# A change to a kernel

A Trainium2 kernel in Tile. Each change is traced through the code before it is run; then its result is given, and at the end why.

## The inputs

From the reference program:

~~~python
D_MODEL = 2048
BATCH = 1
SEQ = 256
DEPTH = 1
HEAD_DIM = D_MODEL // 16
FOX_HEADS = 6
SWA_HEADS = 6
SWA_KV_HEADS = 2
MEM_HEADS = 4
MEM_LEN = 256
WINDOW = 128
Q_BLOCK = 128
D_FF = 5632
EPS = 1e-6
NEG_INF = -1e30
FOX_W = FOX_HEADS * HEAD_DIM
SWA_Q_W = SWA_HEADS * HEAD_DIM
SWA_KV_W = SWA_KV_HEADS * HEAD_DIM
MEM_W = MEM_HEADS * HEAD_DIM
MIX_WIDTH = FOX_W + SWA_Q_W + MEM_W
IN_SPLITS = [FOX_W, FOX_W, FOX_W, FOX_HEADS, SWA_Q_W, SWA_KV_W, SWA_KV_W, MEM_W]
IN_WIDTH = int(sum(IN_SPLITS))
IN_CUTS = [int(c) for c in np.cumsum(IN_SPLITS)[:-1]]
kernel_name = "hybrid_fox_swa_memory_macaron"
_drawn_inputs = setup_inputs
def setup_inputs(seed: int = 0) -> dict:
    key = jax.random.key(seed)
    ks = jax.random.split(key, 32)
    f32 = jnp.float32
    def w(k, shape, fan_in):
        return jax.random.normal(k, shape, f32) * (fan_in ** -0.5)
    def gain(k, shape):
        return 1.0 + 0.02 * jax.random.normal(k, shape, f32)
    L = DEPTH
    return {
        "x": jax.random.normal(ks[0], (BATCH, SEQ, D_MODEL), f32),
        "mem": jax.random.normal(ks[1], (BATCH, MEM_LEN, D_MODEL), f32),
        "ffn1_norm": gain(ks[2], (L, D_MODEL)),
        "ffn1_gate": w(ks[3], (L, D_MODEL, D_FF), D_MODEL),
        "ffn1_up": w(ks[4], (L, D_MODEL, D_FF), D_MODEL),
        "ffn1_down": w(ks[5], (L, D_FF, D_MODEL), D_FF),
        "mix_norm": gain(ks[6], (L, D_MODEL)),
        "mem_norm": gain(ks[7], (L, D_MODEL)),
        "w_in": w(ks[8], (L, D_MODEL, IN_WIDTH), D_MODEL),
        "forget_bias": jax.random.uniform(ks[9], (L, FOX_HEADS), f32, 1.0, 4.0),
        "w_mem_k": w(ks[10], (L, D_MODEL, MEM_W), D_MODEL),
        "w_mem_v": w(ks[11], (L, D_MODEL, MEM_W), D_MODEL),
        "fox_q_gain": gain(ks[12], (L, HEAD_DIM)),
        "fox_k_gain": gain(ks[13], (L, HEAD_DIM)),
        "swa_q_gain": gain(ks[14], (L, HEAD_DIM)),
        "swa_k_gain": gain(ks[15], (L, HEAD_DIM)),
        "swa_sinks": jax.random.normal(ks[16], (L, SWA_HEADS), f32),
        "mem_q_gain": gain(ks[17], (L, HEAD_DIM)),
        "mem_k_gain": gain(ks[18], (L, HEAD_DIM)),
        "w_out": w(ks[19], (L, MIX_WIDTH, D_MODEL), MIX_WIDTH),
        "ffn2_norm": gain(ks[20], (L, D_MODEL)),
        "ffn2_gate": w(ks[21], (L, D_MODEL, D_FF), D_MODEL),
        "ffn2_up": w(ks[22], (L, D_MODEL, D_FF), D_MODEL),
        "ffn2_down": w(ks[23], (L, D_FF, D_MODEL), D_FF),
    }
def setup_inputs(seed=0):
    import zlib
    import numpy as np
    out = dict(_drawn_inputs(seed))
    spreads = {}
    factors = {'ffn1_norm': 6.214,
     'mix_norm': 6.513,
     'mem_norm': 8.0,
     'fox_q_gain': 8.0,
     'fox_k_gain': 8.0,
     'swa_q_gain': 8.0,
     'swa_k_gain': 8.0,
     'swa_sinks': 103.597,
     'mem_q_gain': 8.0,
     'mem_k_gain': 8.0,
     'ffn2_norm': 7.552}
    for name, (base, spread) in spreads.items():
        noise = np.random.default_rng([zlib.crc32(name.encode()), seed]).standard_normal(out[name].shape)
        drawn = base * np.exp(spread * noise) if base else spread * noise
        out[name] = __import__('jax').numpy.asarray(drawn.astype(out[name].dtype))
    for name, factor in factors.items():
        out[name] = (out[name] * factor).astype(out[name].dtype)
    return out
~~~

## The kernel

This version passes the check below. Parts that the changes do not touch are left out, as marked.

~~~python
# ... lines 1 to 4 stand in the diff
from concourse.masks import make_identity
from concourse._compat import with_exitstack
F32 = mybir.dt.float32
F32R = mybir.dt.float32r
I32 = mybir.dt.int32
AF = mybir.ActivationFunctionType
ALU = mybir.AluOpType
AX = mybir.AxisListType
PSUM = bass.MemoryType.PSUM
P = 128
D = 2048
NK = D // P
SEQ = 256
NT = SEQ // P
DFF = 5632
NF = DFF // P
# ... lines 21 to 23 left out
KB = 2
RSQRT_SEED = float(0x5F3759DF)
FOX_Q, FOX_K, FOX_V, FOX_F = 0, 768, 1536, 2304
SWA_Q, SWA_K, SWA_V, MEM_Q = 2310, 3078, 3334, 3590
# ... lines 28 to 48 stand in the diff
            if self.lane[n] is None and not started:
# ... lines 50 to 63 stand in the diff
    def take(self):
        i, self.asked = self.asked, self.asked + 1
        while self.taken < i or i >= self.n and i - self.n not in self.back:
            yield 1
        self.taken += 1
        return i
    def give(self, i):
        self.back.add(i)
@with_exitstack
def hybrid_layer(ctx, tc, x, mem, ffn1_norm, ffn1_gate, ffn1_up, ffn1_down, mix_norm, mem_norm,
# ... lines 74 to 78 left out
    gate1, up1, down1 = ffn1_gate[0], ffn1_up[0], ffn1_down[0]
    gate2, up2, down2 = ffn2_gate[0], ffn2_up[0], ffn2_down[0]
    w_in, w_mem_k, w_mem_v, w_out = w_in[0], w_mem_k[0], w_mem_v[0], w_out[0]
    cpool = ctx.enter_context(tc.tile_pool(name="const", bufs=1))
    r1 = ctx.enter_context(tc.tile_pool(name="r1", bufs=1))
    wpool = ctx.enter_context(tc.tile_pool(name="w", bufs=2))
    small = ctx.enter_context(tc.tile_pool(name="small", bufs=3))
    shift = ctx.enter_context(tc.tile_pool(name="shift", bufs=1))
    shift.tile([P, 8], F32, name="shift")
    ps = ctx.enter_context(tc.tile_pool(name="ps", bufs=1, space=PSUM))
    dpool = ctx.enter_context(tc.tile_pool(name="scratch", bufs=1, space=bass.MemoryType.DRAM))
    def psum(tag, name):
# ... lines 91 to 98 stand in the diff
    graw1 = junk1[0:NK, 0:P]
    def load_x(queue, k0, nk):
        cols = slice(k0 * P, (k0 + nk) * P)
        queue.dma_start(x_sb[:, :, cols], xv[:, :, cols])
    load_x(nc.sync, 0, 2)
    nc.scalar.dma_start(graw1, ffn1_norm[0].rearrange("(k p) -> k p", p=P))
    load_x(nc.scalar, 2, 2)
    first_w = [wpool.tile([P, KB, 512], F32, tag="raw", bufs=4, name=f"first_w{i}") for i in range(2)]
    for k in range(2 * KB):
        nc.sync.dma_start(first_w[k // KB][:, k % KB, :], gate1[k * P:(k + 1) * P, 0:512])
# ... lines 109 to 116 left out
    for _ in range(10):
# ... lines 118 to 125 left out
    sink6 = cpool.tile([P, 6], F32, name="sink6")
    nsink6 = cpool.tile([P, 6], F32, name="nsink6")
# ... lines 128 to 131 left out
    def constants(tag):
# ... lines 133 to 152 left out
        for i, (base, mult, step) in enumerate(((0, 1, -1), (-1, -1, 1), (0, 1, -1))):
            nc.gpsimd.affine_select(out=dist[:, i * P:(i + 1) * P], in_=dist[:, i * P:(i + 1) * P],
                                    compare_op=ALU.is_ge, fill=1e33, base=base, pattern=[[step, P]],
                                    channel_multiplier=mult)
# ... lines 157 to 159 left out
        yield 1
        nc.vector.tensor_copy(gT[:, NK:NK + NG], gp[:, 0, 0:NG])
# ... lines 162 to 169 stand in the diff
        y = small.tile([P, 16], I32, tag="rs_y", name=f"y_{name}")[:, :n]
        nc.vector.tensor_scalar(out=v, in0=ss, scalar1=inv, scalar2=EPS, op0=ALU.mult, op1=ALU.add)
        nc.vector.tensor_scalar(out=t, in0=v.bitcast(I32), scalar1=1, scalar2=None,
                                op0=ALU.logical_shift_right)
        nc.vector.tensor_scalar(out=y, in0=t, scalar1=-1.0, scalar2=RSQRT_SEED, op0=ALU.mult, op1=ALU.add)
        nc.vector.tensor_scalar(out=v, in0=v, scalar1=-0.5, scalar2=None, op0=ALU.mult)
        yf, tf = y.bitcast(F32), t.bitcast(F32)
        for _ in range(3):
            nc.vector.tensor_tensor(out=tf, in0=yf, in1=yf, op=ALU.mult)
# ... lines 179 to 194 stand in the diff
    def transpose_chunk(xT, src, k0, nk, g0, name, pause=1, hi_dve=False, tag2=None):
        def stages(tag):
            sv, dst = src(), xT()
            tp = psum(tag, f"tp_{name}").rearrange("p a b -> p (a b)").rearrange("p (k s) -> p k s", k=4)
            tv = [tp[:, k, :] for k in range(4)]
            if tag2 and nk > 1:
# ... lines 201 to 208 left out
            for k in range(nk):
                g = gT[:, g0 + k0 + k:g0 + k0 + k + 1]
                if hi_dve:
                    nc.vector.tensor_scalar(out=dst[:, k0 + k, 0, :], in0=tv[k], scalar1=g, scalar2=None,
                                            op0=ALU.mult)
                else:
                    nc.scalar.activation(dst[:, k0 + k, 0, :], tv[k], AF.Copy, scale=g)
                nc.vector.scalar_tensor_tensor(out=dst[:, k0 + k, 1, :], in0=tv[k], scalar=g,
                                               in1=dst[:, k0 + k, 0, :].bitcast(F32), op0=ALU.mult,
# ... lines 218 to 266 stand in the diff
        return rsqrt(tot, NT, 1.0 / D, name)
    def mm_rows(acc, aT, kt, wh, wl, first, last):
        w = wh.shape[-1]
        for t in range(NT):
            hi, lo = aT[:, kt, 0, t * P:(t + 1) * P], aT[:, kt, 1, t * P:(t + 1) * P]
            nc.tensor.matmul(acc[:, t, :w], hi, wh, start=first, stop=False)
            nc.tensor.matmul(acc[:, t, :w], hi, wl, start=False, stop=False)
            nc.tensor.matmul(acc[:, t, :w], lo, wh, start=False, stop=last)
    def project(acc, aT, w, c0, width, kts, nk_all, done, name, before=None):
# ... lines 276 to 295 stand in the diff
                hi, lo = (aT[:, k0 + j, i, t * P:(t + 1) * P] for i in range(2))
                nc.tensor.matmul(acc[:, t, :], hi, wh, start=False, stop=False)
                nc.tensor.matmul(acc[:, t, :], hi, wl, start=False, stop=False)
                nc.tensor.matmul(acc[:, t, :], lo, wh, start=False, stop=j == n - 1)
# ... lines 300 to 316 stand in the diff
        for a, v in ((0, wh), (1, wh), (0, wl)):
            for t in range(NT):
                nc.tensor.matmul(acc[:, t, :], aT[:, 0, a, t * P:(t + 1) * P], v, start=a == 0 and v is wh,
                                 stop=False)
        one = split_one(1)
        x_tiles(2)
        mm_rows(acc, aT, 1, *one, False, False)
# ... lines 324 to 337 stand in the diff
            lanes.tick()
    def ffn(xT, before, first, stats, wg, wu, wd, after, beside, last, name):
        with tc.tile_pool(name=f"h_{name}", bufs=1, reuse_waits="tile") as hpool, \
                tc.tile_pool(name=f"ht_{name}", bufs=2, reuse_waits="tile") as htmp:
            hT = hpool.tile([P, NF, 2, SEQ], F32R, name=f"hT_{name}")
# ... lines 343 to 357 stand in the diff
                if j == 0 and first:
                    project_first(acc, xT, wg, *first, f"{name}g{j}")
                else:
                    project(acc, xT, wg, j * 512, 512, [(0, NK)], NK, 0, f"{name}g{j}",
# ... lines 362 to 364 left out
                g = htmp.tile([P, NT, 512], F32, tag="g", bufs=2, name=f"gs{name}{j}")
# ... lines 366 to 379 left out
            for c in range(4):
# ... lines 381 to 387 left out
                project(acc, hT, wd, c * 512, 512, [(0, NF - ending)], NF, 0, f"{name}d{c}",
                        None if c else before_d)
                if ending:
                    project_end(acc, hT, wd, c * 512, NF - ending, ending, f"{name}d{c}", landed)
                else:
                    for t in range(NT):
                        landed(t, 0, 512)
            if beside:
# ... lines 396 to 407 stand in the diff
            k0, nk = XTRANS[k]
            cut = x_sb[:, :, k0 * P:(k0 + nk) * P]
            tags = ("l1", "l0") if k0 == 1 else ("l0", "l1")
            for _ in transpose_chunk(lambda: x0T, lambda: cut, k0, nk, G_FFN1, f"x0_{k0}", 0, k0 == 0,
# ... lines 412 to 418 stand in the diff
    for c in range(4):
        lanes.run(f"ss0_{c}", sum_stages(ss0, xchunk, c, 4 + c))
    lanes.run("x0T", after_x0T())
    lanes.put("consts", constants, ("x0T",))
    memv = mem.rearrange("(t p) d -> p t d", p=P)
    memTs = []
    def turns_a(htmp, turn_tile):
        yield 10
        lanes.finish("consts")
        memTs.append(r1.tile([P, NK, 2, SEQ], F32R, tag="r1", name="memT"))
        for c in range(4):
            raw = htmp.tile([P, NT, 512], F32, tag="g", bufs=2, name=f"mraw{c}")
# ... lines 431 to 441 stand in the diff
    def after1(c, t, c0, width):
        if t == NT - 1:
            x1_there.add(c)
            square_sums(ss1, xchunk(c), c)
# ... lines 446 to 452 stand in the diff
        rm = row_rstd(ssm, "mem")
        slots = {"q": Slots(1), "s": Slots(2), "turn": Slots(2)}
# ... lines 455 to 465 stand in the diff
            s = small.tile([P, NT, 4], F32, tag="hs", name=f"hs_{name}")
            cols = lambda h: slice(off + h * HD, off + (h + 1) * HD)
# ... lines 468 to 512 stand in the diff
        def turns_x1():
# ... lines 514 to 529 stand in the diff
            slots["turn"].give(i3)
        lanes.run("x1T", turns_x1())
# ... lines 532 to 538 stand in the diff
        qkv = r1.tile([P, 32 * SEQ], F32, tag="r1", name="qkv")
        heads = qkv.rearrange("p (n s) -> p n s", s=SEQ)
        mqT, fqT, fkT = heads[:, 0:4, :], heads[:, 4:10, :], heads[:, 10:16, :]
        sqT, skT = heads[:, 16:22, :], heads[:, 22:24, :]
        fv = heads[:, 24:30, :].rearrange("p n s -> p (n s)").rearrange("p (t w) -> p t w", t=NT)
        sv = heads[:, 30:32, :]
        mixT = mx.tile([P, 16, 2, SEQ], F32R, name="mixT")
# ... lines 546 to 549 left out
        nck = nck_all[0:6, 0, :]
        nck_dram = dpool.tile([6, 3 * P], F32, name="nck_dram")
# ... lines 552 to 562 stand in the diff
        def normalise(part, sm, name):
            ri = small.tile([P, NT, 2], F32, tag="ri", name=f"ri_{name}")
            nc.vector.reciprocal(out=ri, in_=sm)
            for i in range(2):
                for t in range(NT):
                    p = part(i, t)
                    nc.vector.tensor_scalar(out=p, in0=p, scalar1=ri[:, t, i:i + 1], scalar2=None, op0=ALU.mult)
# ... lines 570 to 583 stand in the diff
            nc.tensor.matmul(cp[:, 0, 8:14], tri, lf[:, 1, :], start=False, stop=True)
            nc.tensor.matmul(cp[0:6, 1, 0:3 * P], lf[:, 0, :], tri3, start=True, stop=False)
# ... lines 586 to 589 left out
            nc.vector.tensor_scalar(out=nck, in0=cp[0:6, 1, 0:3 * P], scalar1=-1.0, scalar2=None,
                                    op0=ALU.mult)
# ... lines 592 to 594 left out
            lanes.run("mask", add_mask())
        SEG = (slice(0, P), slice(P, 3 * P))
        pTs, held = {}, {}
# ... lines 598 to 606 stand in the diff
            for i in range(2):
                q, k = qT(h0 + i), kT(h0 + i)
                for t, keys in enumerate((k[:, 0:P], k)):
                    nc.tensor.matmul(sp[:, i, SEG[t]], q[:, t * P:(t + 1) * P], keys, start=True, stop=True)
            if fox:
                s = mx.tile([P, 2, 3 * P], F32, name=f"ss_{name}")
            else:
                held[name], s = yield from take("s", f"ss_{name}")
# ... lines 615 to 621 stand in the diff
                        nc.vector.scalar_tensor_tensor(
                            out=s[:, i, SEG[t]], in0=sp[:, i, SEG[t]], scalar=cq[:, t, h0 + i:h0 + i + 1],
                            in1=nck_all[:, h0 + i, SEG[t]], op0=ALU.add, op1=ALU.add)
                else:
                    slope = 2.0 ** (-8.0 * (h0 + i + 1) / 6)
                    nc.vector.scalar_tensor_tensor(out=s[:, i, :], in0=dist, scalar=-slope,
                                                   in1=sp[:, i, 0:3 * P], op0=ALU.mult, op1=ALU.add)
# ... lines 629 to 631 left out
            if not fox:
                nc.vector.tensor_tensor(out=nm, in0=nm,
                                        in1=nsink6[:, None, h0:h0 + 2].to_broadcast([P, NT, 2]),
# ... lines 635 to 641 stand in the diff
                                            in1=sink6[:, None, h0:h0 + 2].to_broadcast([P, NT, 2]),
                                            op=ALU.add)
                    nc.scalar.activation(es, es, AF.Exp)
                for i in range(2):
# ... lines 646 to 652 stand in the diff
                yield 1
            if not by_pe:
                def rest():
                    yield from probabilities()
                    yield from turn_p(s, f"p_{name}")
                lanes.run(f"p_{name}", rest())
                return
            yield from probabilities()
            pp = psum(tag, f"pt_{name}")
# ... lines 662 to 668 stand in the diff
        def values(tag, h0, v, mix0, name):
            po = psum(tag, f"o_{name}")
            pT = pTs[name]
            for i in range(2):
# ... lines 673 to 679 stand in the diff
        def fox_logits(h0):
            return lambda tag: logits(tag, h0, lambda h: fqT[:, h, :], lambda h: fkT[:, h, :], True,
                                      f"f{h0}", h0 > 0)
        def fox_values(h0):
            return lambda tag: values(tag, h0, lambda h: (fv[:, 0, h * HD:(h + 1) * HD],
                                                          fv[:, 1, h * HD:(h + 1) * HD]), 0, f"f{h0}")
        def swa_logits(h0):
            return lambda tag: logits(tag, h0, lambda h: sqT[:, h, :], lambda h: skT[:, h // 3, :], False,
# ... lines 688 to 695 left out
        def mem_stages(tag, h0):
            name = f"m{h0}"
            sp = psum(tag, f"s_{name}")
            for i in range(2):
                for t in range(NT):
                    nc.tensor.matmul(sp[:, i, t * SEQ:(t + 1) * SEQ], mqT[:, h0 + i, t * P:(t + 1) * P],
                                     mkT[:, h0 + i, :], start=True, stop=True)
            nm = small.tile([P, 2, NT], F32, tag="nmm", name=f"nm_{name}")
# ... lines 704 to 722 stand in the diff
            def stages(tag):
# ... lines 724 to 726 left out
                for i in range(2):
# ... lines 728 to 740 stand in the diff
        acc = chunk(FOX_F, 390, "sqa")
# ... lines 742 to 755 stand in the diff
            lanes.put(f"w{h}", swa_values(h), (f"p_w{h}", "sv"))
        for half, (a, b) in (("a", (0, 3)), ("b", (3, 6))):
# ... lines 758 to 764 stand in the diff
                for h in (2, 4):
# ... lines 766 to 772 stand in the diff
                for h in (2, 4):
                    lanes.put(f"v{h}", fox_values(h), (f"p_f{h}", "fva", "fvb"))
        lanes.finish("w0", "w2", "w4", "m0", "m2")
        early, late = [(6, 10)], [(0, 6)]
# ... lines 777 to 789 stand in the diff
            xc = xchunk(c)
            nc.vector.tensor_tensor(out=xc, in0=acc, in1=xc, op=ALU.add)
            if c < 3:
                lanes.run(f"bT{c}", turn(xchunk(c), f"x2{c}", lambda tmp, c=c: scaled(x2T, tmp, 4 * c, G_FFN2)))
            else:
                lanes.put(f"bT{c}", transpose_chunk(lambda: x2T, lambda: xchunk(3), 12, 4, G_FFN2, "x2_3"))
            lanes.run(f"ss2_{c}", sum_stages(ss2, xchunk, c, 3))
        lanes.finish("bT0", "bT1", "bT2")
# ... lines 798 to 809 left out
_OUTS = [((1, 256, 2048), "float32")]
def kernel(**inputs):
# ... lines 812 to 818 left out
    for name in _INS:
        a = _np.ascontiguousarray(inputs[name])
        arrays[f"in_{name}_dram"] = a
        args.append(nc.dram_tensor(f"in_{name}_dram", a.shape, _mybir.dt.from_np(a.dtype), kind="ExternalInput").ap())
    for i, (shape, dtype) in enumerate(_OUTS):
        dt = _mybir.dt.from_np(_np.dtype(dtype))
        args.append(nc.dram_tensor(f"out_{i}_dram", shape, dt, kind="ExternalOutput").ap())
# ... lines 826 to 828 left out
    got = tuple(r.results[0][f"out_{i}_dram"] for i in range(len(_OUTS)))
    return got[0]
~~~

## The check

Each version is built for the chip and then run in the instruction-level simulator with its race detector on. The run must end, and the outputs must be finite and agree with the reference within bounds. A version can fail by a data race, a semaphore race, a deadlock, NaN or inf, wrong values, a read of memory that it has not written, or a refusal by the build. The simulator fills memory that was never written with NaN and refuses most reads of bytes that still belong to an earlier tile. Tile gives a tile its slot at its first write; tiles of one tag take their slots in the order in which the code first writes them, while other ready work may be reordered; a deadlock over slots is found when the kernel is built. The race detector takes semaphore waits and drains, with what follows from them, as order. Queue order serves between TensorE's matmuls and transposes, except in the row-tile case below; on another engine it does not order a compute instruction's write after an earlier compute instruction's read, whatever the distance. It also counts as data races, when nothing orders them, two engines on one PSUM bank and 32-partition quadrant, reads included; two matmuls from different row tiles of one tiling mode into one bank and quadrant; and two Pool instructions in which different Q7 cores both read or both write the same 16 partitions, the cores being counted from each operand's start partition. A wait on an engine's compute instruction covers its earlier compute instructions. Most reads of SBUF or PSUM bytes last written under another tensor's name are refused, padding included.

## Change 1, to the kernel above

~~~diff
--- before.py
+++ after.py
@@ -1,4 +1,3 @@
-from contextlib import ExitStack
 import concourse.bass as bass
 import concourse.tile as tile
 from concourse import mybir
@@ -28,21 +27,25 @@
 class Lanes:
     def __init__(self):
         self.queue, self.free, self.lane, self.done = [], [], [None, None], set()
+        self.room = [0.0, 0.0]
     def put(self, name, make, needs=()):
         self.queue.append((name, make, needs))
-    def run(self, name, gen):
-        self.free.append([name, gen, 0])
+    def run(self, name, gen, first=False):
+        self.free.insert(0 if first else len(self.free), [name, gen, 0, (0.0, 0.0)])
     def _step(self, item):
         item[2] -= 1
-        if item[2] > 0:
+        if item[2] > 0 or any(cost and room <= 0 for cost, room in zip(item[3], self.room)):
             return True
+        self.room = [room - cost for cost, room in zip(item[3], self.room)]
         try:
-            item[2] = next(item[1])
+            r = next(item[1])
+            item[2], item[3] = (r, (0.0, 0.0)) if isinstance(r, int) else (r[0], r[1:])
             return True
         except StopIteration:
             self.done.add(item[0])
             return False
-    def tick(self):
+    def tick(self, room=(0.0, 0.0)):
+        self.room = [min(a + b, b) for a, b in zip(self.room, room)]
         self.free = [i for i in self.free if self._step(i)]
         started = False
         for n in range(2):
@@ -50,14 +53,14 @@
                 for q in self.queue:
                     if all(d in self.done for d in q[2]):
                         self.queue.remove(q)
-                        self.lane[n] = [q[0], q[1](f"l{n}"), 0]
+                        self.lane[n] = [q[0], q[1](f"l{n}"), 0, (0.0, 0.0)]
                         started = True
                         break
             if self.lane[n] is not None and not self._step(self.lane[n]):
                 self.lane[n] = None
     def finish(self, *names):
         while not all(n in self.done for n in names):
-            self.tick()
+            self.tick((1.2, 1.2))
 class Slots:
     def __init__(self, n):
         self.n, self.asked, self.taken, self.back = n, 0, 0, set()
@@ -91,8 +94,7 @@
         return ps.tile([P, 2, 512], F32, tag=tag, bufs=2 if tag == "acc" else 1, name=name)
     lanes = Lanes()
     XLOAD = {}
-    opening = ExitStack()
-    opening.enter_context(tc.manual_schedule())
+    ctx.enter_context(tc.manual_schedule())
     x_sb = cpool.tile([P, NT, D], F32, name="x_sb")
     xv = x.rearrange("(t p) d -> p t d", p=P)
     junk1 = small.tile([P, 512], F32, tag="junk", bufs=1, name="graw1")
@@ -162,8 +164,7 @@
         for i in (0, 2, 4):
             nc.vector.tensor_scalar(out=gT[:, 64 + i:65 + i], in0=gT[:, 64 + i:65 + i],
                                     scalar1=float(HD) ** -0.5, scalar2=None, op0=ALU.mult)
-        tc.keep_in_program_order(
-            nc.vector.tensor_scalar(out=nsink6, in0=sink6, scalar1=-1.0, scalar2=None, op0=ALU.mult))
+        nc.vector.tensor_scalar(out=nsink6, in0=sink6, scalar1=-1.0, scalar2=None, op0=ALU.mult)
     def rsqrt(ss, n, inv, name):
         v = small.tile([P, 16], F32, tag="rs_v", name=f"v_{name}")[:, :n]
         t = small.tile([P, 16], I32, tag="rs_t", name=f"t_{name}")[:, :n]
@@ -179,16 +180,30 @@
             nc.vector.tensor_tensor(out=tf, in0=tf, in1=v, op=ALU.mult)
             nc.vector.scalar_tensor_tensor(out=yf, in0=tf, scalar=1.5, in1=yf, op0=ALU.add, op1=ALU.mult)
         return yf
-    def load_w(w, k0, nk, c0, width, name):
-        raw = wpool.tile([P, KB, 512], F32, tag="raw", bufs=4, name=f"raw_{name}")
-        hi = wpool.tile([P, KB, 512], F32R, tag="hi", bufs=3, name=f"hi_{name}")
-        lo = wpool.tile([P, KB, 512], F32R, tag="lo", bufs=3, name=f"lo_{name}")
-        r, h, l = (t[:, :nk, :width] for t in (raw, hi, lo))
-        nc.sync.dma_start(
-            r, w[k0 * P:(k0 + nk) * P, c0:c0 + width].rearrange("(k p) c -> p k c", p=P))
-        nc.scalar.copy(h, r)
-        nc.vector.tensor_tensor(out=l, in0=r, in1=h.bitcast(F32), op=ALU.subtract)
+    AHEAD = [1]
+    plan, traced = [], []
+    def plan_w(w, c0, width, k0, n, name):
+        for k in range(k0, k0 + n, KB):
+            plan.append((w, k, c0, width, name))
+    def load_w(w, k0, c0, width, name):
+        raw = wpool.tile([P, KB, 512], F32, tag="raw", bufs=4, name=f"raw_{name}_{k0}")
+        hi = wpool.tile([P, KB, 512], F32R, tag="hi", bufs=3, name=f"hi_{name}_{k0}")
+        lo = wpool.tile([P, KB, 512], F32R, tag="lo", bufs=3, name=f"lo_{name}_{k0}")
+        r, h, l = (t[:, :, :width] for t in (raw, hi, lo))
+        if name in XLOAD and k0 in XLOAD[name]:
+            load_x(nc.sync, *XLOAD[name][k0])
+        nc.sync.dma_start(r, w[k0 * P:(k0 + KB) * P, c0:c0 + width].rearrange("(k p) c -> p k c", p=P))
+        split(h, l, r)
         return h, l
+    def weights(name, k):
+        while plan and len(traced) < 1 + AHEAD[0]:
+            traced.append((plan[0][4], plan[0][1], load_w(*plan.pop(0))))
+        got = traced.pop(0)
+        assert got[:2] == (name, k), (got[:2], name, k)
+        return got[2]
+    def room(width):
+        t = 0.93 * KB * 6 * (width + 32) / 2400
+        return t - 0.17 - 1.03e-3 * KB * width, t - 0.22 - 0.81e-3 * KB * width
     def split(dst_hi, dst_lo, src):
         nc.scalar.copy(dst_hi, src)
         nc.vector.tensor_tensor(out=dst_lo, in0=src, in1=dst_hi.bitcast(F32), op=ALU.subtract)
@@ -218,49 +233,45 @@
                                                op1=ALU.subtract)
             yield 1
         return stages
-    def turn_out(tmp, src, name, wait=2):
+    def turn_out(tmp, src, name):
         nt, nk = src.shape[1], src.shape[2] // P
         n = nk * 32
         tmp = tmp[:, 0:nt * 4 * n]
         for t in range(nt):
-            tc.keep_in_program_order(
-                nc.vector.transpose(
-                    out=tmp.rearrange("p (t b k s) -> p t k b s", b=4, t=nt, s=32)[:, t],
-                    in_=src[:, t, :].rearrange("p (k b f) -> p k b f", b=4, f=32)))
-        yield wait
+            nc.vector.transpose(out=tmp.rearrange("p (t b k s) -> p t k b s", b=4, t=nt, s=32)[:, t],
+                                in_=src[:, t, :].rearrange("p (k b f) -> p k b f", b=4, f=32))
         far = dpool.tile([nt, 4, 32, 4, n], F32, name=f"far_{name}")
         for a in range(4):
-            nc.sync.dma_start(far[:, :, :, a, :].rearrange("t b f n -> f (t b) n"),
-                              tmp[32 * a:32 * a + 32, :].rearrange("f (c n) -> f c n", n=n))
-        yield 2
+            nc.gpsimd.dma_start(far[:, :, :, a, :].rearrange("t b f n -> f (t b) n"),
+                                tmp[32 * a:32 * a + 32, :].rearrange("f (c n) -> f c n", n=n))
         return far
     def turn_in(dst, far):
         nt, n = far.shape[0], far.shape[4]
-        return (dst[:, 0:nt * 4 * n].rearrange("p (t n) -> p t n", t=nt),
-                far.rearrange("t b f a n -> (b f) t (a n)"))
+        nc.gpsimd.dma_start(dst[:, 0:nt * 4 * n].rearrange("p (t n) -> p t n", t=nt),
+                            far.rearrange("t b f a n -> (b f) t (a n)"))
     def turned(dst, nt=NT, nk=4):
         return dst[:, 0:nt * 4 * nk * 32].rearrange("p (c k s) -> p k c s", c=4 * nt, s=32)
     def scaled(xT, raw, k0, g0):
         rv = turned(raw)
         for k in range(4):
+            if k % 2 == 0:
+                yield k // 2, 1.0, 1.0
             g = gT[:, g0 + k0 + k:g0 + k0 + k + 1]
             hi, lo = (xT[:, k0 + k, i, :].rearrange("p (c s) -> p c s", s=32) for i in range(2))
             nc.scalar.activation(hi, rv[:, k], AF.Copy, scale=g)
             nc.vector.scalar_tensor_tensor(out=lo, in0=rv[:, k], scalar=g, in1=hi.bitcast(F32), op0=ALU.mult,
                                            op1=ALU.subtract)
-            if k % 2:
-                yield 1
     def turn_chunk(xT, src, tile, k0, g0, name):
-        far = yield from turn_out(tile(f"out_{name}"), src, name)
+        yield 0, 1.4, 0.0
+        far = turn_out(tile(f"out_{name}"), src, name)
         raw = tile(f"in_{name}")
-        nc.sync.dma_start(*turn_in(raw, far))
-        yield 3
+        turn_in(raw, far)
+        yield 5
         yield from scaled(xT, raw, k0, g0)
     def square_sums(ss, src, c):
         for t in range(NT):
             junk = small.tile([P, 512], F32, tag="junk", bufs=1, name="junk")
-            tc.keep_in_program_order(
-                nc.scalar.activation(junk, src[:, t, :], AF.Square, accum_out=ss[:, t, c:c + 1]))
+            nc.scalar.activation(junk, src[:, t, :], AF.Square, accum_out=ss[:, t, c:c + 1])
     def row_rstd(ss, name):
         tot = small.tile([P, NT], F32, tag="rowtot", name=f"tot_{name}")
         nc.vector.tensor_reduce(out=tot, in_=ss, axis=AX.X, op=ALU.add)
@@ -276,20 +287,19 @@
         for k0, n in kts:
             k = k0
             while k < k0 + n:
-                b = min(KB, k0 + n - k)
                 if before:
                     before(k)
-                wh, wl = load_w(w, k, b, c0, width, f"{name}_{k}")
-                for j in range(b):
+                wh, wl = weights(name, k)
+                for j in range(KB):
                     mm_rows(acc, aT, k + j, wh[:, j, :], wl[:, j, :], done == 0, done == nk_all - 1)
                     done += 1
-                k += b
-                lanes.tick()
+                k += KB
+                lanes.tick(room(width))
         return done
     def project_end(acc, aT, w, c0, k0, n, name, landed):
         tiles = []
         for k in range(k0, k0 + n, KB):
-            wh, wl = load_w(w, k, KB, c0, 512, f"{name}_{k}")
+            wh, wl = weights(name, k)
             tiles += [(wh[:, j, :], wl[:, j, :]) for j in range(KB)]
         for t in range(NT):
             for j, (wh, wl) in enumerate(tiles):
@@ -300,17 +310,13 @@
             for c, width in ((0, 256), (256, 256)) if t else ((0, 512),):
                 landed(t, c, width)
         lanes.tick()
-    def project_first(acc, aT, w, x_tiles, ordered, name):
+    def project_first(acc, aT, w, x_tiles, name):
         pairs = [[wpool.tile([P, KB, 512], F32R, tag=tag, bufs=3, name=f"{tag}_{name}_{2 * i}")
                   for tag in ("hi", "lo")] for i in range(2)]
         def split_one(k):
             h, l = (t[:, k % KB, :] for t in pairs[k // KB])
             split(h, l, first_w[k // KB][:, k % KB, :])
             return h, l
-        def batch(k):
-            if k in XLOAD:
-                load_x(nc.sync, *XLOAD[k])
-            return load_w(w, k, KB, 0, 512, f"{name}_{k}")
         x_tiles(0)
         wh, wl = split_one(0)
         x_tiles(1)
@@ -324,14 +330,14 @@
         lanes.tick()
         two, three = split_one(2), split_one(3)
         mm_rows(acc, aT, 2, *two, False, False)
-        nxt = batch(4)
+        traced.append((name, 4, load_w(*plan.pop(0))))
         x_tiles(4)
         mm_rows(acc, aT, 3, *three, False, False)
         lanes.tick()
         for k in range(4, NK, KB):
-            (wh, wl), nxt = nxt, batch(k + KB) if k + KB < NK else None
-            if k == 6:
-                ordered()
+            if k == 8:
+                AHEAD[0] = 2
+            wh, wl = weights(name, k)
             x_tiles(k + KB)
             for j in range(KB):
                 mm_rows(acc, aT, k + j, wh[:, j, :], wl[:, j, :], False, k + j == NK - 1)
@@ -343,15 +349,16 @@
             def turn_tile(n):
                 return htmp.tile([P, 4 * SEQ], F32, tag="turn", bufs=2, name=f"turn_{n}")
             def transpose_h(j, h):
-                far = yield from turn_out(turn_tile(f"out_{name}{j}"), h, f"{name}{j}")
+                yield 0, 1.4, 0.0
+                far = turn_out(turn_tile(f"out_{name}{j}"), h, f"{name}{j}")
                 raw = turn_tile(f"in_{name}{j}")
-                nc.sync.dma_start(*turn_in(raw, far))
-                yield 3
+                turn_in(raw, far)
+                yield 5
                 for b in (0, 2):
+                    yield b // 2, 0.7, 0.6
                     f = slice(4 * j + b, 4 * j + b + 2)
                     split(*(hT[:, f, i, :].rearrange("p k (c s) -> p k c s", s=32) for i in range(2)),
                           turned(raw)[:, b:b + 2])
-                    yield 1
             rstd = None
             for j in range(DFF // 512):
                 acc = psum("acc", f"g{name}{j}")
@@ -396,12 +403,32 @@
                 lanes.finish("turns_a")
     def xchunk(c):
         return x_sb[:, :, c * 512:(c + 1) * 512]
+    def plan_ffn(wg, wu, wd, name, first):
+        for j in range(DFF // 512):
+            for w, kind in ((wg, "g"), (wu, "u")):
+                k0 = 4 if first and j == 0 and w is wg else 0
+                plan_w(w, j * 512, 512, k0, NK - k0, f"{name}{kind}{j}")
+        for c in range(4):
+            plan_w(wd, c * 512, 512, 0, NF, f"{name}d{c}")
+    W_IN = [(MEM_Q, 512, "mq"), (FOX_F, 390, "sqa"), (SWA_K, 512, "skv"), (SWA_Q + 384, 384, "sqb")]
+    for half, a in (("a", 0), ("b", 384)):
+        W_IN += [(FOX_Q + a, 384, f"fq{half}"), (FOX_K + a, 384, f"fk{half}")]
+    W_IN += [(FOX_V, 384, "fva"), (FOX_V + 384, 384, "fvb")]
+    W_OUT = [(0, 6, 10), (1, 6, 10), (0, 0, 6), (1, 0, 6), (2, 0, 16), (3, 0, 16)]
+    plan_ffn(gate1, up1, down1, "a", True)
+    plan_w(w_mem_k, 0, 512, 0, NK, "mk")
+    plan_w(w_mem_v, 0, 512, 0, NK, "mv")
+    for c0, width, n in W_IN:
+        plan_w(w_in, c0, width, 0, NK, n)
+    for c, k0, n in W_OUT:
+        plan_w(w_out, c * 512, 512, k0, n, f"wo{c}")
+    plan_ffn(gate2, up2, down2, "b", False)
     ss0 = cpool.tile([P, NT, 4], F32, name="ss0")
     ss1 = cpool.tile([P, NT, 4], F32, name="ss1")
     ssm = cpool.tile([P, NT, 4], F32, name="ssm")
     ss2 = cpool.tile([P, NT, 4], F32, name="ss2")
     x0T = r1.tile([P, NK, 2, SEQ], F32R, tag="r1", name="x0T")
-    XLOAD.update({6: (6, 2), 8: (8, 4), 10: (12, 4)})
+    XLOAD["ag0"] = {6: (6, 2), 8: (8, 4), 10: (12, 4)}
     XTRANS = {0: (0, 1), 1: (1, 1), 2: (2, 2), 4: (4, 2), 6: (6, 2), 8: (8, 4), 12: (12, 4)}
     def x_tiles(k):
         if k in XTRANS:
@@ -412,7 +439,7 @@
                                      tags[1])(tags[0]):
                 pass
     def sum_stages(ss, src, c, wait=None):
-        yield 2 + c if wait is None else wait
+        yield (2 + c if wait is None else wait), 0.0, 1.4
         square_sums(ss, src(c), c)
     def after_x0T():
         yield 7
@@ -431,11 +458,13 @@
             nc.sync.dma_start(raw, memv[:, :, c * 512:(c + 1) * 512])
             yield 3
             yield from turn_chunk(memTs[0], raw, turn_tile, 4 * c, G_MEM, f"m{c}")
+            yield 1, 0.0, 1.4
             square_sums(ssm, raw, c)
         for c in range(3):
             while c not in x1_there:
                 yield 1
-            fars.append((yield from turn_out(turn_tile(f"out_x1{c}"), xchunk(c), f"x1{c}")))
+            yield 4, 1.4, 0.0
+            fars.append(turn_out(turn_tile(f"out_x1{c}"), xchunk(c), f"x1{c}"))
     fars, x1_there = [], set()
     def beside_a(htmp, turn_tile):
         lanes.run("turns_a", turns_a(htmp, turn_tile))
@@ -446,7 +475,7 @@
     def stats0():
         lanes.finish(*(f"ss0_{c}" for c in range(4)))
         return row_rstd(ss0, "x0")
-    ffn(x0T, None, (x_tiles, opening.close), stats0, gate1, up1, down1, after1, beside_a, False, "a")
+    ffn(x0T, None, (x_tiles,), stats0, gate1, up1, down1, after1, beside_a, False, "a")
     memT = memTs[0]
     with tc.tile_pool(name="mix", bufs=1, reuse_waits="tile") as mx, \
             tc.tile_pool(name="mixt", bufs=2, reuse_waits="tile") as mt:
@@ -455,11 +484,13 @@
         def take(tag, name):
             i = yield from slots[tag].take()
             return i, mt.tile([P, 4 * SEQ], F32, tag=tag, bufs=slots[tag].n, name=name)
-        def turn(src, name, out):
+        def turn(src, name, out, then=None):
             i, tmp = yield from take("turn", f"turn_{name}")
-            far = yield from turn_out(tmp, src, name, 1)
-            nc.sync.dma_start(*turn_in(tmp, far))
-            yield 3
+            yield 0, 0.17 + 1.05e-3 * src.shape[1] * src.shape[2], 0.0
+            turn_in(tmp, turn_out(tmp, src, name))
+            if then:
+                then()
+            yield 5
             yield from out(tmp)
             slots["turn"].give(i)
         def heads_T(acc, nh, r, gi, dst, name, off=0, by_pe=False):
@@ -468,45 +499,41 @@
             gain = gT[:, G_HEAD + gi:G_HEAD + gi + 1]
             nc.vector.memset(s, 1.0)
             for t in range(NT):
+                yield t, 0.0, 0.56 * nh
                 for h in range(nh):
                     junk = small.tile([P, 512], F32, tag="junk", bufs=1, name="junkh")[:, 0:HD]
                     nc.scalar.activation(junk, acc[:, t, cols(h)], AF.Square, scale=r[:, t:t + 1],
                                          accum_out=s[:, t, h:h + 1])
-                yield 1
+            yield 1, 2.6, 0.0
             rq = rsqrt(s.rearrange("p t h -> p (t h)"), NT * 4, 1.0 / HD, name)
             rq = rq.rearrange("p (t h) -> p t h", t=NT)
             nc.vector.tensor_tensor(out=rq, in0=rq, in1=r[:, :, None].to_broadcast([P, NT, 4]),
                                     op=ALU.mult)
-            yield 2
             iq, q = yield from take("q", f"q_{name}")
+            yield 1, 0.0, 0.31 * 2 * nh
             q = q[:, 0:NT * nh * HD].rearrange("p (t w) -> p t w", t=NT)
             for t in range(NT):
                 for h in range(nh):
                     nc.scalar.activation(q[:, t, h * HD:(h + 1) * HD], acc[:, t, cols(h)], AF.Copy,
                                          scale=rq[:, t, h:h + 1])
-            yield 2
+            if not by_pe:
+                lanes.done.add(f"{name}.acc")
+            yield 1
             if by_pe:
                 tv = acc.rearrange("p a b -> p (a b)")[:, :nh * SEQ].rearrange("p (h s) -> p h s", h=nh)
                 for h in range(nh):
                     for t in range(NT):
                         nc.tensor.transpose(tv[:, h, t * P:(t + 1) * P], q[:, t, h * HD:(h + 1) * HD], ident)
                 slots["q"].give(iq)
-                yield 1
+                yield 1, 0.0, 0.8
                 nc.scalar.activation(dst, tv, AF.Copy, scale=gain)
+                lanes.done.add(f"{name}.acc")
                 return
             def out(tmp):
+                yield 0, 0.0, 0.8
                 nc.scalar.activation(dst.rearrange("p h (c s) -> p h c s", s=32), turned(tmp, NT, nh), AF.Copy,
                                      scale=gain)
-                yield 1
-            i, tmp = yield from take("turn", f"turn_{name}")
-            stages = turn_out(tmp, q, name, 1)
-            yield next(stages)
-            slots["q"].give(iq)
-            far = yield from stages
-            nc.sync.dma_start(*turn_in(tmp, far))
-            yield 3
-            yield from out(tmp)
-            slots["turn"].give(i)
+            yield from turn(q, name, out, lambda: slots["q"].give(iq))
         mkT = mx.tile([P, 4, SEQ], F32, name="mkT")
         mv = mx.tile([P, NT, 512], F32, name="mv")
         x1T = mx.tile([P, NK, 2, SEQ], F32R, name="x1T")
@@ -514,16 +541,18 @@
             raws = []
             for c in range(2):
                 raws.append((yield from take("s", f"in_x1{c}")))
-                nc.sync.dma_start(*turn_in(raws[c][1], fars[c]))
+                turn_in(raws[c][1], fars[c])
             i3, out3 = yield from take("turn", "out_x13")
-            far3 = yield from turn_out(out3, xchunk(3), "x13")
-            nc.sync.dma_start(*turn_in(out3, far3))
+            yield 1, 1.4, 0.0
+            far3 = turn_out(out3, xchunk(3), "x13")
+            turn_in(out3, far3)
+            yield 2
             for c in range(2):
                 yield from scaled(x1T, raws[c][1], 4 * c, G_MIX)
                 slots["s"].give(raws[c][0])
                 if c == 0:
                     i2, raw2 = yield from take("s", "in_x12")
-                    nc.sync.dma_start(*turn_in(raw2, fars[2]))
+                    turn_in(raw2, fars[2])
             yield from scaled(x1T, raw2, 8, G_MIX)
             slots["s"].give(i2)
             yield from scaled(x1T, out3, 12, G_MIX)
@@ -532,7 +561,7 @@
         r1s = row_rstd(ss1, "x1")
         acc = psum("acc", "mk")
         project(acc, memT, w_mem_k, 0, 512, [(0, NK)], NK, 0, "mk")
-        lanes.run("mk", heads_T(acc, 4, rm, 5, mkT, "mk"))
+        lanes.run("mk", heads_T(acc, 4, rm, 5, mkT, "mk"), True)
         acc = psum("acc", "mv")
         project(acc, memT, w_mem_v, 0, 512, [(0, NK)], NK, 0, "mv")
         lanes.finish("mk", "x1T")
@@ -552,11 +581,14 @@
         def rows(acc, r, dst, c0=0):
             for t in range(NT):
                 w = dst.shape[-1]
+                yield 0, 0.0, 0.7
                 nc.scalar.activation(dst[:, t, :], acc[:, t, c0:c0 + w], AF.Copy, scale=r[:, t:t + 1])
-            yield 1
+        held_by = [("mk.acc",), ("mv",)]
         def chunk(c0, width, name):
+            lanes.finish(*held_by[-2])
             acc = psum("acc", name)
             project(acc, x1T, w_in, c0, width, [(0, NK)], NK, 0, name)
+            held_by.append(("sv", "sk.acc") if name == "skv" else (name if name[:2] == "fv" else f"{name}.acc",))
             return acc
         def put_heads(h0, po):
             split(mixT[:, h0:h0 + 2, 0, :], mixT[:, h0:h0 + 2, 1, :], po[:, :, 0:SEQ])
@@ -570,14 +602,14 @@
         def add_mask():
             yield 6
             for h in range(6):
+                yield 1, 0.55, 0.0
                 nc.vector.tensor_tensor(out=nck_all[:, h, :], in0=nck_all[:, h, :], in1=cmask, op=ALU.add)
-                yield 1
         def forget(tag):
             nc.vector.scalar_tensor_tensor(out=lf, in0=z, scalar=-1.0, in1=z, op0=ALU.mult, op1=ALU.min)
             nc.scalar.activation(lf, lf, AF.Exp)
             nc.scalar.activation(lf, lf, AF.Ln, bias=1.0)
             nc.vector.scalar_tensor_tensor(out=lf, in0=z, scalar=0.0, in1=lf, op0=ALU.min, op1=ALU.subtract)
-            yield 3
+            yield 2
             cp = psum(tag, "cps")
             nc.tensor.matmul(cp[:, 0, 0:6], tri, lf[:, 0, :], start=True, stop=True)
             nc.tensor.matmul(cp[:, 0, 8:14], ones, lf[:, 0, :], start=True, stop=False)
@@ -598,9 +630,9 @@
         def turn_p(s, name):
             flat = s.rearrange("p i s -> p (i s)")
             def out(tmp):
+                yield 0, 0.0, 1.0
                 nc.scalar.copy(flat.rearrange("p (k c s) -> p k c s", c=4, s=32),
                                turned(tmp, 1, flat.shape[1] // P))
-                yield 1
             yield from turn(flat[:, None, :], name, out)
         def logits(tag, h0, qT, kT, fox, name, by_pe):
             sp = psum(tag, f"s_{name}")
@@ -615,7 +647,7 @@
                 s = s[:, 0:6 * P].rearrange("p (i s) -> p i s", i=2)
             nm = small.tile([P, NT, 2], F32, tag="nm", name=f"nm_{name}")
             sm = small.tile([P, NT, 2], F32, tag="sm", name=f"sm_{name}")
-            yield 3
+            yield 1, 2.8 if fox else 2.3, 0.0
             for i in range(2):
                 if fox:
                     for t in range(NT):
@@ -635,7 +667,7 @@
                                         op=ALU.min)
             pTs[name] = s
             def probabilities():
-                yield 3
+                yield 1, 0.0, 2.6
                 if not fox:
                     es = small.tile([P, NT, 2], F32, tag="es", name=f"es_{name}")
                     nc.vector.tensor_tensor(out=es, in0=nm,
@@ -646,7 +678,7 @@
                     for t in range(NT):
                         nc.scalar.activation(s[:, i, SEG[t]], s[:, i, SEG[t]], AF.Exp,
                                              bias=nm[:, t, i:i + 1], accum_out=sm[:, t, i:i + 1])
-                yield 3
+                yield 1, 1.5, 0.0
                 if not fox:
                     nc.vector.tensor_tensor(out=sm, in0=sm, in1=es, op=ALU.add)
                 normalise(lambda i, t: s[:, i, SEG[t]], sm, name)
@@ -662,7 +694,7 @@
             for i in range(2):
                 for j in range(3):
                     nc.tensor.transpose(pp[:, i, j * P:(j + 1) * P], s[:, i, j * P:(j + 1) * P], ident)
-            yield 1
+            yield 1, 0.0, 0.85
             nc.scalar.copy(s, pp[:, :, 0:3 * P])
             yield 1
             lanes.done.add(f"p_{name}")
@@ -673,7 +705,7 @@
                 v0, v1 = v(h0 + i)
                 nc.tensor.matmul(po[:, i, 0:SEQ], v0, pT[:, i, 0:SEQ], start=True, stop=False)
                 nc.tensor.matmul(po[:, i, P:SEQ], v1, pT[:, i, SEQ:3 * P], start=False, stop=True)
-            yield 2
+            yield 1, 0.7, 0.6
             put_heads(mix0 + h0, po)
             if name in held:
                 slots["s"].give(held[name])
@@ -704,19 +736,19 @@
             held[name], s = yield from take("s", f"ss_{name}")
             s = pTs[name] = s.rearrange("p (i s) -> p i s", i=2)
             part = lambda i, t: s[:, i, :].rearrange("p (k t s) -> p t k s", k=2, t=NT)[:, t]
-            yield 2
+            yield 1, 1.2, 0.0
             nc.vector.tensor_reduce(out=nm, in_=sp.rearrange("p i (t s) -> p i t s", t=NT), axis=AX.X,
                                     op=ALU.max, negate=True)
             sm = small.tile([P, NT, 2], F32, tag="sm", name=f"sm_{name}")
-            yield 1
+            yield 1, 0.0, 2.8
             for i in range(2):
                 for t in range(NT):
                     nc.scalar.activation(part(i, t), sp[:, i, t * SEQ:(t + 1) * SEQ].rearrange(
                         "p (k s) -> p k s", k=2), AF.Exp, bias=nm[:, i, t:t + 1], accum_out=sm[:, t, i:i + 1])
-            yield 1
             def rest():
+                yield 1, 1.7, 0.0
                 normalise(part, sm, name)
-                yield 3
+                yield 1
                 yield from turn_p(s, f"p_{name}")
             lanes.run(f"p_{name}", rest())
         def mem_values(h0):
@@ -728,13 +760,13 @@
                     for k in range(2):
                         nc.tensor.matmul(po[:, i, 0:SEQ], mv[:, k, (h0 + i) * HD:(h0 + i + 1) * HD],
                                          pT[:, i, k * SEQ:(k + 1) * SEQ], start=k == 0, stop=k == 1)
-                yield 1
+                yield 1, 0.7, 0.6
                 put_heads(12 + h0, po)
                 slots["s"].give(held[name])
             return stages
-        lanes.run("mv", rows(acc, rm, mv))
+        lanes.run("mv", rows(acc, rm, mv), True)
         acc = chunk(MEM_Q, 512, "mq")
-        lanes.run("mq", heads_T(acc, 4, r1s, 4, mqT, "mq"))
+        lanes.run("mq", heads_T(acc, 4, r1s, 4, mqT, "mq"), True)
         for h in (0, 2):
             lanes.put(f"ml{h}", mem_logits(h), ("mk", "mq"))
             lanes.put(f"m{h}", mem_values(h), (f"p_m{h}", "mv"))
@@ -742,14 +774,14 @@
         for t in range(NT):
             nc.vector.scalar_tensor_tensor(out=z[:, t, :], in0=acc[:, t, 0:6], scalar=r1s[:, t:t + 1],
                                            in1=bias6, op0=ALU.mult, op1=ALU.add)
-        lanes.run("sqa", heads_T(acc, 3, r1s, 2, sqT[:, 0:3, :], "sqa", 6))
+        lanes.run("sqa", heads_T(acc, 3, r1s, 2, sqT[:, 0:3, :], "sqa", 6), True)
         lanes.put("forget", forget)
         acc = chunk(SWA_K, 512, "skv")
-        lanes.run("sv", rows(acc, r1s, sv, 256))
-        lanes.run("sk", heads_T(acc, 2, r1s, 3, skT, "sk"))
+        lanes.run("sv", rows(acc, r1s, sv, 256), True)
+        lanes.run("sk", heads_T(acc, 2, r1s, 3, skT, "sk"), True)
         lanes.put("wl0", swa_logits(0), ("sqa", "sk"))
         acc = chunk(SWA_Q + 384, 384, "sqb")
-        lanes.run("sqb", heads_T(acc, 3, r1s, 2, sqT[:, 3:6, :], "sqb"))
+        lanes.run("sqb", heads_T(acc, 3, r1s, 2, sqT[:, 3:6, :], "sqb"), True)
         for h in (2, 4):
             lanes.put(f"wl{h}", swa_logits(h), ("sqa", "sqb", "sk"))
         for h in (0, 2, 4):
@@ -758,7 +790,7 @@
             for g, (c0, dst) in enumerate(((FOX_Q, fqT), (FOX_K, fkT))):
                 name = f"f{'qk'[g]}{half}"
                 acc = chunk(c0 + a * HD, 384, name)
-                lanes.run(name, heads_T(acc, 3, r1s, g, dst[:, a:b, :], name, by_pe=name == "fkb"))
+                lanes.run(name, heads_T(acc, 3, r1s, g, dst[:, a:b, :], name, by_pe=name == "fkb"), True)
             if half == "a":
                 lanes.put("f0", fox_logits(0), ("mask", "fqa", "fka"))
             else:
@@ -766,7 +798,7 @@
                     lanes.put(f"f{h}", fox_logits(h), ("mask", "fqa", "fka", "fqb", "fkb"))
         for half, a in (("a", 0), ("b", 384)):
             acc = chunk(FOX_V + a, 384, f"fv{half}")
-            lanes.run(f"fv{half}", rows(acc, r1s, fv[:, :, a:a + 384]))
+            lanes.run(f"fv{half}", rows(acc, r1s, fv[:, :, a:a + 384]), True)
             if half == "a":
                 lanes.put("v0", fox_values(0), ("p_f0", "fva"))
             else:
@@ -777,13 +809,13 @@
         accs, done = [], []
         for c in range(2):
             accs.append(psum("acc", f"wo{c}"))
-            done.append(project(accs[c], mixT, w_out, c * 512, 512, early, 16, 0, f"wo{c}e"))
+            done.append(project(accs[c], mixT, w_out, c * 512, 512, early, 16, 0, f"wo{c}"))
         lanes.finish("v0", "v2", "v4")
         x2T = r1.tile([P, NK, 2, SEQ], F32R, tag="r1", name="x2T")
         for c in range(4):
             if c < 2:
                 acc = accs[c]
-                project(acc, mixT, w_out, c * 512, 512, late, 16, done[c], f"wo{c}l")
+                project(acc, mixT, w_out, c * 512, 512, late, 16, done[c], f"wo{c}")
             else:
                 acc = psum("acc", f"wo{c}")
                 project(acc, mixT, w_out, c * 512, 512, [(0, 16)], 16, 0, f"wo{c}")
~~~

### Trace

1. The hunks in order.
 - `Lanes`: adds per-engine budgets `room` and tuple yields; `run` gains `first`.
 - `opening` goes, and `tc.manual_schedule()` lasts to the end of the kernel; the `keep_in_program_order` calls go.
 - `load_w` is driven by `plan`/`traced`, with `AHEAD` 1 then 2; tags raw (4), hi and lo (3).
 - `turn_out`/`turn_in`: the DMAs move to `nc.gpsimd`, with no yields between them.
 - `project`, `project_end` and `project_first` fetch through `weights`.
 - `transpose_h` and `turns_a`: new pauses; tag turn (2).
 - The plan lists appear.
 - Mix: `turn` gains `then`, and `heads_T` marks `.acc` done.
 - `chunk` finishes `held_by[-2]` before it takes tag acc (2).
 - Costs appear in rows, logits, probabilities and values.
 - wo names lose their e/l suffix.

2. Lanes. Can a tuple yield break `_step`? `r[0], r[1:]` gives the pause and two costs; `yield 0, 1.4, 0.0` parses as a tuple. An item with a cost is held while room is at or below 0. `tick` sets room to min(a+b, b). At width 512, `room` gives t = 0.93·12·544/2400 = 2.53, so about 1.30 for VectorE and 1.48 for ScalarE. At 384 it is also positive (t = 1.93; about 0.97 and 1.09). `finish` ticks with 1.2. `project_first` ticks with zero, which only postpones costed work. No starvation arises from the arithmetic.

3. Plan order against use. `weights` asserts name and k. For ffn a, g0 is planned from k0 = 4, and `project_first` appends `(name, 4, …)`, name "ag0". In mix the planned order is mk, mv, mq, sqa, skv, sqb, fqa, fka, fqb, fkb, fva, fvb. The calls match it, with widths 512, 390, 512, 384 and so on. W_OUT gives wo0 6..15, wo1 6..15, wo0 0..5, wo1 0..5, wo2, wo3; the calls are early, early, then in the c loop late, late, full, full. All counts are even, so KB = 2 steps never run short. The "u" call and `ending` are in left-out lines.

4. Weight slots under program order. Is a fourth hi tile written before the first is read? At k = 4, traced holds 4; 6 is loaded and 4 is popped. The pairs for k 0..3 took two hi slots and 4 the third; 6 takes pair 0's slot, whose matmuls on k 0 and 1 are already written. At k = 8 `AHEAD` becomes 2: 10 and 12 load, leaving 8, 10, 12 live, with 6 consumed. In steady state each `weights` call finds two traced, loads one and pops one, and the popped batch's matmuls are written before the next call. Three live against three buffers. raw is released by the split in the same `load_w`. `project_end` gathers what it fetches before any matmul; that is safe where the plan is by then empty, as at the tail of the last d chunk, though `ending` itself is not printed.

5. x loads. `XLOAD["ag0"]` fires inside `load_w`: x columns of 6 are loaded at `weights(4)`, before `x_tiles(6)`; of 8 at `weights(6)`, before `x_tiles(8)`; of 12 at `weights(8)` through key 10, before `x_tiles(12)` at k = 10. Every transpose follows its load, so no unwritten x is read.

6. Turns on gpsimd. The operands are SBUF and DRAM, and the DMA does not transpose, so the Pool queue is legal. The four stores write far and one load reads it; the Trainium skill (DMA page) states that two DMAs on one queue are not ordered, so a wait is needed. Those accesses are on pool tiles, so Tile emits the semaphore. `turn_in(tmp, …)` overwrites tmp, which the stores read; that is the same tracking. Each store has 32·8 runs of 128 floats or fewer, so few descriptors. This closes.

7. PSUM tag acc, two slots, program order. Does a third acc come before the first's readers are written? mq waits for mk.acc, sqa for mv, skv for mq.acc, sqb for sqa.acc, fqa for sv and sk.acc, and so on; fvb waits for fkb.acc. `.acc` is added after the q copies, the last acc reads, or, for `by_pe`, after the copy of `tv`. wo0 needs fva's slot: `rows` run first in the list, two 0.7 steps during fvb's eight ticks, so they are written. wo1 needs fvb's, with five ticks in wo0's early part. wo2 follows the add on wo0. Closed.

8. Tag rs_y, three slots. rm, r1s and each `rq` live there. When mq's rq is written, mk's is consumed (mk.acc), so rm, r1s and mq make three. When sqa's is written, mv is done, so rm is free. When sk's is written, mq's is free: r1s, sqa, sk. sqb starts after sqa.acc. The count never reaches four. The hs tiles stay within three by the same waits.

9. Tag turn in ffn, two slots. `transpose_h` writes out, then in, then reads in after 5 ticks and two costed pauses, about 8 ticks. Consecutive j are 16 ticks apart, so in_j is read before in_{j+1} is written. `turns_a` yields 10 first, which clears the final h turn; within it the chunks are serial. The x1 turns release out through their own stores. memT takes r1's one slot after x0T's readers; where `beside` is called is in left-out lines.

10. Slots in Python. q (1) is given by `then` right after the turn's stores; its holder waits only on "turn", whose holders need nothing further. Could both lanes hold swa logits that wait for "s" while m0 and m2, which give it, find no lane? m0 and m2 stand earlier in the queue. ml0 and ml2 start once mq is done, during skv or sqb, and p_m0 follows about 12 to 18 ticks later. wl0 needs sk and wl2 needs sqb, each some 13 ticks after its chunk, and q is served one at a time. So m0 tends to be ready before wl2 can fill the second lane. This rests on tick counts and stays the least certain place.

11. PSUM lane tags l0/l1. mem_logits drops its final yield, but the exps that read `sp` are already written when the generator ends. The fox and swa logits read sp in the lane before `rest` is queued. The next tenant is written later. No stale read.

12. Removed `keep_in_program_order` on turn transposes, square sums and nsink6: the whole body now lies inside `manual_schedule`, and data dependencies on pool tiles keep their waits. The values are unchanged, as the split arithmetic and the accumulation flags (`done`) are the same; wo's `done` still carries 10 into the late part.

13. Weighing. No race, arithmetic change or unwritten read was found. The risk is a slot deadlock, now that everything follows the written order. The riskiest new access is the third acc tile, and `lanes.finish(*held_by[-2])` closes it; the s-slot and lane timing is the residual. The forecast is a pass.

Verdict before the run: it passes the check (chance of passing: 69 in 100).

### Result

The version passed the check.

## Why change 1 passed

A near version deadlocked:

~~~text
DeadlockException: Deadlock detected!
Tile fvb_7754 (needed by I-7761, InstMatmult from kernel.py::283) is waiting for a slot of tag 'acc' of pool 'ps' (bufs=2); all of that tag's slots are held by fkb_7302, fva_7533.
Tile hi_fvb_6_7780 (needed by I-7783, InstTensorCopy from kernel.py::208) is waiting for a slot of tag 'hi' of pool 'w' (bufs=3); all of that tag's slots are held by hi_fvb_0_7703, hi_fvb_2_7727, hi_fvb_4_7756.
Tile raw_fvb_14_7863 (needed by I-7866, InstDMACopy from kernel.py::195) is waiting for a slot of tag 'raw' of pool 'w' (bufs=4); all of that tag's slots are held by raw_fvb_10_7824, raw_fvb_12_7844, raw_fvb_6_7779, raw_fvb_8_7798.
[cut]
~~~

From that version to this one (the hunks that bear on the fault; 4 others are left out):

~~~diff
--- before.py
+++ after.py
@@ -31,6 +31,6 @@
     def put(self, name, make, needs=()):
         self.queue.append((name, make, needs))
-    def run(self, name, gen):
-        self.free.append([name, gen, 0, (0.0, 0.0)])
+    def run(self, name, gen, first=False):
+        self.free.insert(0 if first else len(self.free), [name, gen, 0, (0.0, 0.0)])
     def _step(self, item):
         item[2] -= 1
@@ -517,4 +517,6 @@
                     nc.scalar.activation(q[:, t, h * HD:(h + 1) * HD], acc[:, t, cols(h)], AF.Copy,
                                          scale=rq[:, t, h:h + 1])
+            if not by_pe:
+                lanes.done.add(f"{name}.acc")
             yield 1
             if by_pe:
@@ -526,4 +528,5 @@
                 yield 1, 0.0, 0.8
                 nc.scalar.activation(dst, tv, AF.Copy, scale=gain)
+                lanes.done.add(f"{name}.acc")
                 return
             def out(tmp):
@@ -581,7 +584,10 @@
                 yield 0, 0.0, 0.7
                 nc.scalar.activation(dst[:, t, :], acc[:, t, c0:c0 + w], AF.Copy, scale=r[:, t:t + 1])
+        held_by = [("mk.acc",), ("mv",)]
         def chunk(c0, width, name):
+            lanes.finish(*held_by[-2])
             acc = psum("acc", name)
             project(acc, x1T, w_in, c0, width, [(0, NK)], NK, 0, name)
+            held_by.append(("sv", "sk.acc") if name == "skv" else (name if name[:2] == "fv" else f"{name}.acc",))
             return acc
         def put_heads(h0, po):
@@ -793,5 +799,5 @@
         for half, a in (("a", 0), ("b", 384)):
             acc = chunk(FOX_V + a, 384, f"fv{half}")
-            lanes.run(f"fv{half}", rows(acc, r1s, fv[:, :, a:a + 384]))
+            lanes.run(f"fv{half}", rows(acc, r1s, fv[:, :, a:a + 384]), True)
             if half == "a":
                 lanes.put("v0", fox_values(0), ("p_f0", "fva"))
~~~

Under `tc.manual_schedule()` each engine keeps its written order, so with tag "acc" (`bufs=2`) a third acc tile's first matmul deadlocks if both slots stay held by tiles with an access that is written behind it on its own engine, or behind work that waits for it. That is the place where the near version broke. The near version's message names it: `fvb_7754` waits for a slot while "all of that tag's slots are held by fkb_7302, fva_7533". That version wrote fvb's matmuls while fkb's acc still had accesses to come: likely the `by_pe` transposes and the copy from `tv`. They were probably delayed because `lanes.run` appended the head work behind older items, which spent the room first. The raw line of the message is backlog behind it.

Here `chunk` calls `lanes.finish(*held_by[-2])` before `psum("acc", name)`. For fvb that is `fkb.acc`, added only after `nc.scalar.activation(dst, tv, AF.Copy, scale=gain)`. Other heads add theirs after the q copies, the last acc reads. `run(..., True)` puts the acc readers at the front, so they get room first; whether `finish` alone would do is not run. The rule of written order comes from `tc.manual_schedule()` together with the check's statement of slots, and the message shows the slots held.

On a chip. No chip run of this version is shown, and a pass in the simulator leaves that open.

The trace in hindsight. Step 7 decided it: "fvb waits for fkb.acc" is exactly the pair in the message. Its tick counts for wo0 and wo1 are estimates; the pass settles that they suffice. Step 8 holds: sqb's `chunk` waits for `sqa.acc`, and sk's `rq` may still be unread when sqb's is written, but r1s, sk and sqb make three; the step does not list that case. Step 6 is false at "32·8 runs of 128 floats or fewer": `turn_p` passes one row block of 768 or 1024 columns, so its stores have 32·4 runs of 192 or 256 floats; the descriptors stay few. Step 10 is false at "whose holders need nothing further": `turns_x1` holds a turn slot while it takes an s slot, though it has just given one back. Step 10 rested on tick guesses; the pass settles that doubt for the build. Steps 3, 4 and 9 leaned on left-out lines.

To carry over. When a kernel moves to a written-order schedule with generators that postpone work, check for each two-slot PSUM tag that every reader of the tile two allocations back is written before the new tile's first matmul.
